# A change to a kernel

A Trainium2 kernel in Tile. Each change is traced through the code before it is run; then its result is given, and at the end why.

## The inputs

From the reference program:

~~~python
D_MODEL = 1024
BATCH = 1
SEQ = 128
DEPTH = 2
DEC_BATCH = 1
DEC_SEQ = 512
PAST_LEN = 128
GRID_W = 64
Q_BLOCK = 128
HEAD_DIM = 64
GA_HEADS = 8
GA_KV_HEADS = 2
NA_HEADS = 8
NA_WIN_ROWS = 8
NA_WIN_COLS = 16
SSM_WIDTH = 512
SSM_GROUP_CH = 16
SSM_GROUPS = SSM_WIDTH // SSM_GROUP_CH
SSM_STATE = 64
D_FF = 2816
N_BRANCH = 3
ROPE_THETA = 10000.0
EPS = 1e-6
STEP_MIN = 1e-3
STEP_MAX = 1e-1
GA_Q_W = GA_HEADS * HEAD_DIM
GA_KV_W = GA_KV_HEADS * HEAD_DIM
NA_W = NA_HEADS * HEAD_DIM
IN_SPLITS = (GA_Q_W, GA_KV_W, GA_KV_W, SSM_WIDTH, NA_W, NA_W, NA_W, N_BRANCH * D_MODEL)
IN_WIDTH = GA_Q_W + 2 * GA_KV_W + SSM_WIDTH + 3 * NA_W + N_BRANCH * D_MODEL
kernel_name = 'hybrid_flow_trunk_step'
~~~

The reference program's inputs, by name, type and shape:

~~~text
x_prompt: float32 [1, 128, 1024]
x_sample: float32 [1, 512, 1024]
c: float32 [1, 1024]
cache_ga_k: float32 [1, 2, 128, 2, 64]
cache_ga_v: float32 [1, 2, 128, 2, 64]
cache_na_k: float32 [1, 2, 128, 8, 64]
cache_na_v: float32 [1, 2, 128, 8, 64]
state_ssm_re: float32 [1, 2, 2, 32, 64]
state_ssm_im: float32 [1, 2, 2, 32, 64]
c_ctx: float32 [1024]
w_mod: float32 [2, 1024, 6144]
b_mod: float32 [2, 6144]
norm_g: float32 [2, 4, 1024]
w_in: float32 [2, 1024, 5888]
qk_norm_g: float32 [2, 2, 64]
na_rpb: float32 [2, 8, 15, 31]
ssm_lam_re: float32 [2, 2, 32, 64]
ssm_lam_im: float32 [2, 2, 32, 64]
ssm_log_step: float32 [2, 2, 32]
ssm_b_re: float32 [2, 2, 32, 64, 16]
ssm_b_im: float32 [2, 2, 32, 64, 16]
ssm_c_re: float32 [2, 2, 32, 16, 64]
ssm_c_im: float32 [2, 2, 32, 16, 64]
ssm_d: float32 [2, 512]
w_glu: float32 [2, 512, 512]
w_br_a: float32 [2, 512, 1024]
w_br_b: float32 [2, 512, 1024]
w_br_c: float32 [2, 512, 1024]
w_out: float32 [2, 1024, 1024]
w_up: float32 [2, 1024, 5632]
conv_w: float32 [2, 3, 5632]
conv_b: float32 [2, 5632]
w_down: float32 [2, 2816, 1024]
~~~

## The kernel

This version passes the check below. Parts that the changes do not touch are left out, as marked.

~~~python
from contextlib import ExitStack
import numpy as np
import concourse.bass as bass
import concourse.tile as tile
from concourse import mybir
from concourse.masks import make_identity
F = mybir.dt.float32
R = mybir.dt.float32r
I32 = mybir.dt.int32
ALU = mybir.AluOpType
AF = mybir.ActivationFunctionType
AX = mybir.AxisListType
NL = 2
D = 1024
NT = 640
HA = 384
EPS = 1e-6
NFF = 22
CP = 643
MAGIC = 12582912.0
INV_2PI = 0.15915494309189535
PI_C1 = 6.28125
PI_C2 = 0.0019350051879882812
PI_C3 = 3.019916050561733e-07
HALF_PI = 1.5707963267948966
PI_MAX = 3.1415925
RSQ_C = float(2.0 ** -64.5 / 2.0886)
HALVES = ((0, HA), (HA, NT - HA))
B_LRE, B_LIM, B_LST, B_H0, B_SD, B_CW, B_CB, B_BM, B_NG, NBLOB = (
    0, 64, 128, 192, 256, 260, 392, 436, 484, 516)
AHEAD = (14, 12)
EARLY = (4, 2)
HALF_U = (0, 4)
HALF_UP = 5
KEEP = {8: 7, NFF: 3}
GROUPS = {8: ((0, 1), (2,), (3, 4)), NFF: ((0, 1, 2), (3, 4))}
ORDER = {8: (range(8), range(1, 8), (1, 2, 7, 6, 5, 4, 3, 0)), NFF: (range(NFF), range(NFF - 1, -1, -1))}
NCH = NL * (134 + sum(k - n for k, n in KEEP.items()))
class Trunk:
    def __init__(self, tc, A, O):
        self.tc, self.nc, self.A, self.O = tc, tc.nc, A, O
        self.held, self.place = {}, {}
        self.keys, self.kept = [], {}
    def top(self):
        return self.tc.high_priority()
    def run_all(self, gen):
        for _ in gen:
            pass
    def weave(self, gen, bg, rate):
        due = 0.0
        for _ in gen:
            due += rate
            while due >= 1.0:
                next(bg, None)
                due -= 1.0
            yield
        yield from bg
    def ps(self):
        self.n_ps += 1
        if self.n_ps % 3 == 0 and not self.apart:
            return self.m1()
        return self.p_mm.tile([128, 512], F, tag="mm", name="mm", bufs=2)
    def m1(self):
        return self.p_m1.tile([128, 512], F, tag="m1", name="m1")
    def tq(self):
        return self.p_tq.tile([128, 512], F, tag="tq", name="tq")
    def px(self):
        return self.p_mx.tile([128, 512], F, tag="mx", name="mx")
    def tp(self, name="tp"):
        return self.p_tp.tile([128, 512], F, tag="tp", name=name)
    def tt(self, out, a, b, op):
        return self.nc.vector.tensor_tensor(out=out, in0=a, in1=b, op=op)
    def mul(self, out, a, b):
        self.tt(out, a, b, ALU.mult)
    def add(self, out, a, b):
        self.tt(out, a, b, ALU.add)
    def sub(self, out, a, b):
        return self.tt(out, a, b, ALU.subtract)
    def ts(self, out, a, s1, op0, s2=None, op1=None):
        if op1 is None:
            self.nc.vector.tensor_scalar(out=out, in0=a, scalar1=s1, scalar2=None, op0=op0)
        else:
            self.nc.vector.tensor_scalar(out=out, in0=a, scalar1=s1, scalar2=s2, op0=op0, op1=op1)
    def stt(self, out, a, s, b, op0, op1):
        self.nc.vector.scalar_tensor_tensor(out=out, in0=a, scalar=s, in1=b, op0=op0, op1=op1)
    def cpy(self, out, a):
        self.nc.vector.tensor_copy(out=out, in_=a)
    def act(self, out, a, func=AF.Copy, scale=None, bias=None, accum=None):
        kw = {}
        if scale is not None:
            kw["scale"] = scale
        if bias is not None:
            kw["bias"] = bias
        if accum is not None:
            kw["accum_out"] = accum
        return self.nc.scalar.activation(out=out, in_=a, func=func, **kw)
    def memset(self, out, value):
        self.nc.vector.memset(out, value)
    def dma(self, out, in_):
        return self.nc.sync.dma_start(out=out, in_=in_)
    def st(self, shape, tag):
        return self.p_st.tile(shape, F, tag=tag, name=tag)
    def split(self, hi, lo, src, scale=None):
        if scale is None:
            return self.act(hi, src), self.sub(lo, src, hi.bitcast(F))
        else:
            self.act(hi, src, scale=scale)
            self.stt(lo, src, scale, hi.bitcast(F), ALU.mult, ALU.subtract)
    def rsqrt(self, ss, n, count, tag):
        ms, y, t = (self.st([128, n], f"rs{x}{tag}") for x in "myt")
        self.ts(ms, ss, 1.0 / count, ALU.mult, EPS, ALU.add)
        self.nc.vector.tensor_scalar(
            out=t.bitcast(I32), in0=ms.bitcast(I32), scalar1=1, scalar2=0x7FFFFFFF,
            op0=ALU.logical_shift_right, op1=ALU.bitwise_xor)
        self.ts(y, t, RSQ_C, ALU.mult)
        for _ in range(3):
            self.stt(t, y, -0.5, y, ALU.mult, ALU.mult)
            self.mul(t, t, ms)
            self.stt(y, t, 1.5, y, ALU.add, ALU.mult)
        return y
    def ws_init(self):
        self.third = None
        self.n_load = self.n_prep = self.n_use = 0
        self.raw_t, self.hl_t = {}, {}
    def ws_load(self, upto):
        while self.n_load < min(upto, NCH):
            if self.n_load in self.hl_t:
                self.n_load += 1
                continue
            pool = self.p_raw
            if self.third is not None and self.n_load % 3 == 2:
                pool = self.third
            t = pool.tile([128, 1024], F, tag="raw", name="raw")
            self.last_ws = self.dma(t, self.A["wst"][self.n_load])
            self.raw_t[self.n_load] = t
            self.n_load += 1
    def ws_prep(self, upto):
        while self.n_prep < min(upto, NCH):
            i = self.n_prep
            self.ws_load(i + 1)
            if i not in self.hl_t:
                if i in self.place:
                    hi, lo = self.place.pop(i)
                else:
                    hi = self.p_hi.tile([128, 1024], R, tag="hi", name="hi")
                    lo = self.p_lo.tile([128, 1024], R, tag="lo", name="lo")
# ... lines 147 to 153 left out
    def ws_early(self, first, n, pool):
        for i in range(first, first + n):
            raw = self.p_raw.tile([128, 1024], F, tag="raw", name="raw")
            self.dma(raw, self.A["wst"][i])
            self.hl_t[i] = [pool.tile([128, 1024], R, tag=f"{x}{i % 2}", name=f"e{x}") for x in ("hi", "lo")]
            self.split(*self.hl_t[i], raw)
    def ws_next(self, *key):
        i = self.n_use
        self.keys.append(key)
        with self.top():
            self.ws_prep(i + 3)
            self.ws_load(i + 5)
        self.n_use += 1
        return self.hl_t.pop(i)
    def w_view(self, K, *key):
        return [t.rearrange("p (k c) -> p k c", k=K) for t in self.ws_next(*key)]
    def w_pair(self, *key):
        t2 = [t.rearrange("p (j k c) -> p j k c", j=2, k=4) for t in self.ws_next(*key)]
        return [[t[:, j] for t in t2] for j in range(2)]
    def mm(self, out, lhsT, rhs, start, stop):
        return self.nc.tensor.matmul(out=out, lhsT=lhsT, rhs=rhs, start=start, stop=stop)
    def transpose(self, out, in_):
        return self.nc.tensor.transpose(out, in_, self.ident)
    def fm_half(self, out, w, a, K, c, n):
        wh, wl = w
        for k in range(K):
            ah, al = (x[:, c:c + n] for x in a(k))
            self.mm(out, wh[:, k, :], ah, k == 0, False)
            self.mm(out, wh[:, k, :], al, False, False)
            self.last_mm = self.mm(out, wl[:, k, :], ah, False, k == K - 1)
    def fm_quarters(self, items):
        banks = (self.ps(), self.ps(), self.ps(), self.tq())
        W = [self.w_view(8, *key) for key, _ in items]
# ... lines 187 to 199 left out
    def fm_run(self, items, skew=0):
        order = [(i, hf) for hf in range(2) for i in range(skew)]
        order += [(i, hf) for i in range(skew, len(items)) for hf in range(2)]
        W, hs = {}, self.h
        for i, hf in order:
            key, evac = items[i]
            if i not in W:
# ... lines 207 to 215 left out
    def tm_run(self, name, l, kper, n, evac):
        outs = [self.px() if t < 2 else self.ps() for t in range(5)]
        for k0 in range(0, 8, kper):
            hi, lo = self.w_view(kper, name, l, k0 // kper)
            for j in range(kper):
                k = k0 + j
                for t, o in enumerate(outs):
                    a = slice(t * 128, t * 128 + 128)
                    self.mm(o[:, :n], self.h[0][:, k, a], hi[:, j, :], k == 0, False)
                    self.mm(o[:, :n], self.h[0][:, k, a], lo[:, j, :], False, False)
# ... lines 226 to 230 left out
    def run(self):
        with ExitStack() as es:
# ... lines 233 to 240 left out
            self.p_lo = self.pool(es, "lo", 3)
            self.p_h = self.pool(es, "h")
            self.p_s = self.pool(es, "slots")
            self.extra()
            self.setup()
            for l in range(NL):
                self.mixer(l)
                self.mix_out(l)
                self.ffn(l)
            self.es_skew.close()
            self.es_x.close()
    def extra(self):
        es = self.es_x = ExitStack()
        self.p_mx = self.pool(es, "mx", 2, space=bass.MemoryType.PSUM)
        self.p_tq = self.pool(es, "tq", space=bass.MemoryType.PSUM)
        self.p_m1 = self.pool(es, "m1", space=bass.MemoryType.PSUM)
        self.apart = False
    def pool(self, es, name, bufs=1, **kw):
        return es.enter_context(self.tc.tile_pool(name=name, bufs=bufs, **kw))
    def scratch(self):
        return self.p_d.tile([128, 1024], F, tag="scratch", name="scratch")
    def slot_m(self, dt=F):
        return self.p_s.tile([128, 8, NT], dt, tag="m", name="m")
    def slot_a(self, shape, dt=F):
        return self.p_s.tile(shape, dt, tag="a", name="a")
    def slot_v(self):
        return self.p_s.tile([128, 6, NT], F, tag="v", name="v")
    def alloc_h(self):
        self.h = [self.p_h.tile([128, 8, NT], R, tag=f"h{i}", name="h") for i in range(2)]
    def setup(self):
        nc, A, c = self.nc, self.A, self.p_c
        dt = lambda shape, name: self.p_d.tile(shape, F, name=name)
# ... lines 273 to 283 left out
        cc = c.tile([128, 16], F, name="cc")
        self.dma(cc, A["cc"])
        self.sgn = c.tile([128, 1], F, name="sgn")
        self.dmask = c.tile([128, 16], F, name="dmask")
        self.ident = c.tile([128, 128], F, name="ident")
# ... lines 289 to 291 left out
        self.scv = c.tile([128, 8, 32], F, name="scv")
# ... lines 293 to 297 left out
        with ExitStack() as es:
# ... lines 299 to 301 left out
            def load(i):
                vec, half = i % 2, i // 2
                t = pool.tile([128, 8, 512], F, tag="wm", name="wm", bufs=3)
                src = A["wmod"][0, vec].rearrange("k p c -> p k c")
                for k in (0, 4):
                    self.first = self.dma(t[:, k:k + 4], src[:, k:k + 4, half * 512:half * 512 + 512])
                wm.append(t)
            self.load_blob(0)
            self.dma(self.sgn, A["sgn"])
            self.dma(self.dmask, A["dmask"])
            self.es_pre = ExitStack()
            self.p_s5 = self.pool(self.es_pre, "s5pre", side="right")
            pre = self.s5_bases(0)
            next(pre)
# ... lines 316 to 326 left out
            def unit(i):
                acc = accs[i] = self.px()
                for k in range(8):
                    for q in range(4):
                        self.mm(acc[32 * q:32 * q + 32, 0:128], self.scv[:, k, :],
                                wm[i][:, k, q * 128:q * 128 + 128], k == 0, k == 7)
            def columns(i):
                self.mod_columns(0, i % 2, accs[i], 128, slice(4 * (i // 2), 4 * (i // 2) + 4), pool)
            for t in range(5):
                self.act(junk[:, 0:D], xs[:, t], AF.Square, accum=ss[:, t:t + 1])
            rs = self.rsqrt(ss, 5, D, "5")
            for t in range(5):
                self.ts(xs[:, t], xs[:, t], rs[:, t:t + 1], ALU.mult)
                for q in range(2):
# ... lines 341 to 348 left out
                    else:
                        self.act(o, v)
            def hidden(c0, c1, k):
                r = slice(c0, c0 + c1)
                for s, q in ((0, slice(0, 128)), (1, slice(max(c0, 128), c0 + c1))):
                    if s or c0 == 0:
                        sh, gsc = (self.modc[0][:, i, s, k:k + 1] for i in range(2))
                        x, hi = xT[:, k, q], self.h[0][:, k, q]
                        if c0:
                            self.act(x, x, AF.Identity, scale=gsc, bias=sh)
                            continue
                        y = self.act(hi, x, AF.Identity, scale=gsc, bias=sh)
                        self.ts(x, x, gsc, ALU.mult, sh, ALU.add)
                if c0:
                    y = self.act(self.h[0][:, k, r], xT[:, k, r])
                return y, self.sub(self.h[1][:, k, r], xT[:, k, r], self.h[0][:, k, r].bitcast(F))
            after = [turned]
            for half in range(2):
                with ExitStack() as order:
                    for x in after:
                        order.enter_context(self.tc.issue_after(x.ins))
                    for i in (2 * half, 2 * half + 1):
                        unit(i)
                    for i in (2 * half, 2 * half + 1):
                        columns(i)
                if half == 0:
                    self.ws_prep(2)
                for c0, c1 in HALVES:
                    for k in range(4 * half, 4 * half + 4):
                        after = hidden(c0, c1, k)
                with self.tc.issue_after(after[1].ins):
                    for _ in range(4 if half == 0 else 12):
# ... lines 381 to 385 left out
    def load_blob(self, l):
        t = self.p_c.tile([128, NBLOB], F, tag=f"blob{l}", name=f"blob{l}")
        self.dma(t, self.A["blob"][l])
        self.blob[l] = t
        self.modc[l] = self.p_c.tile([128, 6, 2, 8], F, tag=f"modc{l}", name=f"modc{l}")
    def mod_columns(self, l, vec, acc, n, kb, pool):
        sb = pool.tile([128, 128], F, tag="ad", name="adsb")
        self.act(sb, acc[:, :n])
        self.transpose(acc[:, 256:384], sb)
        self.mod_store(l, vec, acc, n, kb)
    def mod_store(self, l, vec, acc, n, kb):
        nb = n // 128
        src = acc[:, 256:256 + n].rearrange("p (b q r) -> p b q r", b=nb, r=32)[:, :, :, 0:2]
        dst = self.modc[l][:, vec, :, kb].rearrange("p s (q b) -> p b q s", b=nb)
        col = lambda c0: (self.blob[l][:, c0:c0 + 8][:, kb].rearrange("p (q b) -> p b q", b=nb)
                          .unsqueeze(3).to_broadcast([128, nb, 4, 2]))
        self.add(dst, src, col(B_BM + vec * 8))
        if vec in (1, 4):
            self.ts(dst, dst, 1.0, ALU.add)
            self.mul(dst, dst, col(B_NG + 8 * (0 if vec == 1 else 2)))
    def adaln(self, todo, pool, bank, size, bufs):
# ... lines 407 to 409 left out
        def load():
            i = next(chunks, None)
            if i is not None:
                raws.append(pool.tile([128, 1024], F, tag="ar", name="ar", bufs=bufs))
                self.dma(raws[-1], self.A["wmod"][i])
        for _ in range(bufs - size):
            load()
        for l, v, ks in groups:
            for _ in ks:
                load()
                yield
            ts = [(k, raws.pop(0)) for k in ks]
            acc = bank()
            with self.top(), ExitStack() as es:
                es.enter_context(self.tc.issue_after(self.last_mm.ins))
                for i, (k, t) in enumerate(ts[-1:] + ts[:-1]):
                    for q in range(4):
                        x = self.mm(acc[32 * q:32 * q + 32, 0:256], self.scv[:, k, :], t[:, q * 256:q * 256 + 256],
                                    i == 0, i == len(ks) - 1)
                    if i == 0:
                        es.enter_context(self.tc.issue_after(x.ins))
                if ks[0] == 0:
                    part = pool.tile([128, 256], F, tag="ap", name="ap")
# ... lines 433 to 437 left out
            if v in (2, 5):
                gb = pool.tile([128, 1024], F, tag="ar", name="gb", bufs=bufs)[:, 0:512].rearrange("p (j c) -> p j c", j=2)
# ... lines 440 to 445 left out
            for c in (0, 128):
                self.transpose(acc[:, 256 + c:384 + c], part[:, c:c + 128])
            self.mod_store(l, v, acc, 256, slice(0, 8))
    def norm_in(self, t, xt, xn, rs, l, which):
        self.act(xn, xt, scale=rs)
        s = 0 if t == 0 else 1
        sh, gsc = (self.modc[l][:, 3 * which + i, s, :] for i in range(2))
        h32 = self.p_t.tile([128, 8, 128], F, tag="h32", name="h32", bufs=2)
# ... lines 454 to 468 left out
    def tails(self, outs, xt, nxt):
        n, cp = len(outs), {}
        ss = self.st([128, 3, 2], "ss1")
        with self.top():
            for i, (t, o) in enumerate(outs.items()):
                cp[t] = self.p_t.tile([128, D], F, tag="cp", name="cp", bufs=3)
                for hf in range(2):
                    c = slice(hf * 512, hf * 512 + 512)
                    junk = self.p_t.tile([128, 512], F, tag="jk", name="jk")
                    self.act(junk, o[hf], AF.Square, accum=ss[:, i, hf:hf + 1])
                    self.mul(cp[t][:, c], o[hf], self.gg[0 if t == 0 else 1][:, c])
        s2, s3 = self.st([128, 3], "ss2"), self.st([128, 3], "ss3")
        self.add(s2[:, :n], ss[:, :n, 0], ss[:, :n, 1])
        rs = self.rsqrt(s2[:, :n], n, D, "1")
        for i, t in enumerate(outs):
            if nxt is None:
                for hf in range(2):
                    c = slice(hf * 512, hf * 512 + 512)
                    self.stt(xt[t][:, c], cp[t][:, c], rs[:, i:i + 1], xt[t][:, c], ALU.mult, ALU.add)
                    self.dma(self.O["y"][t][:, c], xt[t][:, c])
            else:
                self.stt(xt[t], cp[t], rs[:, i:i + 1], xt[t], ALU.mult, ALU.add)
                self.dma(self.xd[t], xt[t])
                self.act(cp[t], xt[t], AF.Square, accum=s3[:, i:i + 1])
        if nxt is not None:
            rs = self.rsqrt(s3[:, :n], n, D, "1")
            for i, t in enumerate(outs):
                self.mark = self.norm_in(t, xt[t], cp[t], rs[:, i:i + 1], *nxt)
    def tok_down(self, name, l, K, src, tiles, outs, order, last):
        parts, order = {}, list(order)
        def tiles_of(k):
            return (0, 1, 2) if K == 8 and k == 0 and tiles == (0, 1) else tiles
        def prep(i):
            if i < len(order):
                k = order[i]
                ts = tiles_of(k)
                c0, n = ts[0] * 128, len(ts) * 128
                hi = self.p_sp.tile([128, HA], R, tag="sph", name="sph")
                lo = self.p_sp.tile([128, HA], R, tag="spl", name="spl")
                s, sc = src(k, c0, n)
                self.split(hi[:, :n], lo[:, :n], s, sc)
                parts[k] = hi, lo
        def flags(t):
            self.n_mm[t] = self.n_mm.get(t, 0) + 1
            return self.n_mm[t] == 1, self.n_mm[t] == K
        n_end = len(order) - 2 * last
        prep(0)
        for i, k in enumerate(order[:n_end]):
            prep(i + 1)
            if k in self.kept:
                hi, lo = self.kept[k]
            else:
                hi, lo = self.ws_next(name, l, k)
                if tiles[0] == 0 and k >= K - KEEP[K]:
                    self.kept[k] = hi, lo
            ph, pl = parts.pop(k)
            with ExitStack() as es:
                if K == 8 and tiles[0] == 3 and i == 6:
                    es.enter_context(self.tc.issue_after(self.turned.ins))
                ts = tiles_of(k)
                for t in ts:
                    a = slice((t - ts[0]) * 128, (t - ts[0] + 1) * 128)
                    first, final = flags(t)
                    for o, c in zip(outs[t], (slice(0, 512), slice(512, 1024))):
                        self.mm(o, ph[:, a], hi[:, c], first, False)
                        self.mm(o, ph[:, a], lo[:, c], False, False)
                    for o, c in zip(outs[t], (slice(0, 512), slice(512, 1024))):
                        self.mm(o, pl[:, a], hi[:, c], False, final)
            yield
        if last:
            ops = []
            for i, k in enumerate(order[n_end:]):
                prep(n_end + i)
                ops.append((*self.ws_next(name, l, k), *parts.pop(k)))
            with ExitStack() as es:
                for t in tiles:
                    a = slice((t - tiles[0]) * 128, (t - tiles[0] + 1) * 128)
                    for o, c in zip(outs[t], (slice(0, 512), slice(512, 1024))):
                        for n, (hi, lo, ph, pl) in enumerate(ops):
                            self.mm(o, ph[:, a], hi[:, c], False, False)
                            self.mm(o, ph[:, a], lo[:, c], False, False)
                            x = self.mm(o, pl[:, a], hi[:, c], False, n == len(ops) - 1)
                        es.enter_context(self.tc.issue_after(x.ins))
    def out_phase(self, name, K, src, l, which, nxt):
        if which == 0:
            room = [self.slot_a([128, 5, 1024], R), self.p_s.tile([128, 3, 1024], R, tag="v", name="keep")]
            room = [r[:, i] for r in room for i in range(r.shape[1])]
            self.place = {self.n_use + 3 + i: room[2 * i:2 * i + 2] for i in range(4)}
        self.es_skew = ExitStack()
        self.p_sp = self.pool(self.es_skew, "sp", 2 if nxt else 3, side="right")
        if nxt is None:
            self.p_raw = self.pool(self.es_skew, "rawl", 4, side="right")
        else:
            p_skew = self.pool(self.es_skew, "skew", side="right")
            if K == NFF:
                self.third = self.pool(self.es_skew, "third", side="right")
            first = self.n_use + 2 * K - KEEP[K]
            ahead = {8: (1, 3), NFF: (8, 12)}[K]
        with ExitStack() as es:
            self.p_t = self.pool(es, "tail", side="right")
            self.gg = [self.p_t.tile([128, D], F, tag=f"gg{s}", name="gg") for s in range(2)]
            xsrc = [self.A["x"][t] for t in range(5)] if (l, which) == (0, 0) else self.xd
            if nxt is not None:
                self.alloc_h()
            self.kept, self.n_mm, outs = {}, {}, {}
            for tiles, order in zip(GROUPS[K], ORDER[K]):
                ps, px, tq = self.ps, self.px, self.tq
# ... lines 576 to 578 left out
                    banks = {0: (ps, ps, ps, px, px, tq), 3: (ps, ps, ps, px)}
                b = [f() for f in banks[tiles[0]]]
                for i in range(len(b) // 2):
                    outs[tiles[0] + i] = b[2 * i:2 * i + 2]
                xt = {t: self.p_t.tile([128, D], F, tag="x", name="xt", bufs=3) for t in tiles}
                last = nxt is None and tiles[0] == 3
                for i, _ in enumerate(self.tok_down(name, l, K, src, tiles, outs, order, last)):
                    with self.tc.issue_after(self.last_ws.ins):
                        if tiles[0] == 0 and i in (1, 2):
                            self.dma(self.gg[i - 1], self.ggd[l][which][i - 1].to_broadcast([128, D]))
                        if i == {0: 4, 2: 0, 3: 0}[tiles[0]]:
                            for t in tiles:
                                self.dma(xt[t], xsrc[t])
                    if nxt is not None and tiles[0] == 0 and i in ahead:
                        self.ws_early(first + ahead.index(i), 1, p_skew)
                for ts in [tiles] if nxt is not None else [(t,) for t in tiles]:
                    self.tails({t: outs[t] for t in ts}, xt, nxt)
                if tiles[-1] == 2 and nxt is not None:
                    self.held = {i: self.mark for i in range(first, first + 8)}
            self.third = None
    def mixer(self, l):
        with ExitStack() as ey:
            p_y = self.pool(ey, "y")
            with ExitStack() as ek, ExitStack() as ec:
                p_z = self.pool(ek, "z")
                zt = p_z.tile([128, 5, NT], F, tag="zt", name="zt")
                va = p_z.tile([128, 6, 128], F, tag="va", name="va")
                HS = self.slot_a([128, 82, 2, 32])
                U = self.slot_v().rearrange("p a (b c) -> p a b c", c=80) if l else self.U0
                self.run_all(self.zu(l, U))
                if l:
                    self.es_skew.close()
                with self.top():
                    self.s5_sums(l, U, HS)
                if l == 0:
                    with ExitStack() as et:
                        self.run_all(self.s5_taps(0, self.tq, self.pool(et, "taps", side="right")))
                    self.es_pre.close()
                p_k = self.pool(ek, "kst")
                p_q = self.pool(ek, "ga")
                with ExitStack() as eb:
                    p_b = self.pool(eb, "s5b", side="right")
                    with self.top():
                        self.s5_scan(l, p_z, HS)
# ... lines 623 to 641 left out
                with ExitStack() as eg:
                    G = self.glu(l, self.pool(eg, "gelu", side="right"))
# ... lines 644 to 647 left out
            with ExitStack() as en:
                p_na = self.pool(en, "na")
                self.VN = self.p_s.tile([128, 6, 512], F, tag="v", name="vn")
# ... lines 651 to 653 left out
    def dense_gqa(self, l, G):
        yield from self.br(l, 1, lambda k: (G[:, 0, k], G[:, 1, k]))
        self.Ga = self.slot_a([128, 8, NT])
        for j in range(8):
            self.dma(self.Ga[:, j], self.gd[0][j])
    def gates(self, l, pool):
        items = []
        for b, js in ((1, range(8)), (0, range(8)), (2, range(EARLY[l]))):
            for j in js:
                def evac(half, ps, c, n, b=b, j=j):
                    if b == 1:
                        self.act(self.M[:, j, c:c + n], ps, AF.Tanh, scale=0.5)
                        return
                    t = pool.tile([128, n], F, tag=f"gst{half}", name="gst")
                    self.act(t, ps, AF.Tanh, scale=0.5)
                    self.dma(self.gd[b][j][:, c:c + n], t)
                items.append((("gate", l, b, j), evac))
        return self.fm_run(items)
    def mix_out(self, l):
        M = self.M
        self.out_phase("w_out", 8, lambda k, c, n: (M[:, k, c:c + n], 0.5), l, 0, (l, 1))
    def zu(self, l, U):
        items = self.zu_items(l, U)
        if l == 0:
            yield from self.zu0
            items = items[2:]
        yield from self.fm_run(items, HALF_U[l])
    def zu_items(self, l, U):
        items = []
        for j in range(4):
            def evac(half, ps, c, n, j=j):
                u = U[:, j]
                self.act(u[:, :, c // 8:(c + n) // 8].rearrange("p t c -> p c t"),
                         ps.rearrange("p (c t) -> p c t", t=8))
                if half == 1:
                    self.dma(self.ud[j].rearrange("t p c -> p t c"), u)
            items.append((("zu", l, j), evac))
        return items
    def zqkv(self, l, zt, va):
        def copy(t, dst, src):
            if t % 2:
                self.cpy(dst, src)
            else:
                self.act(dst, src)
        def ev_q(t, o):
            copy(t, zt[:, t, 0:512], o)
        def ev_kv(t, o):
            self.act(zt[:, t, 512:640], o[:, 0:128])
            copy(t, va[:, t], o[:, 128:256])
            if t == 0:
                self.dma(self.O["ga_v"][l], va[:, 0])
        self.dma(va[:, 5], self.A["cva"][l])
        return self.tm_run("zq", l, 2, 512, ev_q), self.tm_run("zkv", l, 4, 256, ev_kv)
    def nv(self, l, VN):
        def evac(t, o):
            self.act(VN[:, t], o)
            if t == 0:
                self.dma(self.O["na_v"][l], VN[:, 0])
        self.dma(VN[:, 5], self.A["cvn"][l])
        return self.tm_run("nv", l, 2, 512, evac)
    def gate(self, l, b, dst, js=range(8)):
        items = []
        for j in js:
            def evac(half, ps, c, n, j=j):
                self.act(dst[:, j, c:c + n], ps, AF.Tanh, scale=0.5)
            items.append((("gate", l, b, j), evac))
        return self.fm_run(items)
    def br(self, l, b, y, G=None):
        M = self.M
# ... lines 723 to 737 left out
    def scores(self, out, q, k, klo, qv, kv):
        self.mm(out, qv(q), kv(k), True, False)
        self.mm(out, qv(q), kv(klo), False, True)
    def transpose_P(self, parts, pool, npt):
        pt = []
        for g in range(0, len(parts), 4):
            n = len(parts[g:g + 4])
            tp = self.tp("PT")
            for i, x in enumerate(parts[g:g + 4]):
                self.transpose(tp[:, i * 128:i * 128 + 128], x)
            sb = pool.tile([128, 512], F, tag="PT", name="PT", bufs=npt)
            self.act(sb[:, :n * 128], tp[:, :n * 128])
            pt.extend(sb[:, i * 128:i * 128 + 128] for i in range(n))
        return pt
    def softmax(self, P, src, nk):
        m, sm, r = (self.st([128, 2], x) for x in ("mx", "sm", "rc"))
        for hh in range(2):
            c = slice(hh, hh + 1)
            wide = len(src[hh].shape) == 3
            self.nc.vector.tensor_reduce(out=m[:, c], in_=src[hh], axis=AX.XY if wide else AX.X, op=ALU.max, negate=True)
            o = P[:, hh, :nk]
            self.act(o.rearrange("p (b c) -> p b c", b=2) if wide else o, src[hh], AF.Exp, bias=m[:, c],
                     accum=sm[:, c])
            self.nc.vector.reciprocal(out=r[:, c], in_=sm[:, c])
            self.ts(P[:, hh, :nk], P[:, hh, :nk], r[:, c], ALU.mult)
    def pv(self, o, units, v):
        with ExitStack() as es:
            first = True
            for u in range(len(units) - 1, -1, -1):
                tiles, pt = units[u]
                n = len(tiles)
                for i in range(n - 1, -1, -1):
                    for hh in range(2):
# ... lines 771 to 776 left out
    def gqa(self, pool, p_sc, zt, va):
        for p in range(4):
            q = self.stack(pool, zt, p)
            for t in (1, 2, 3, 4, 0):
                self.gqa_unit(pool, p_sc, p, t, q, va)
                yield
    def gqa_prep(self, l, pool, p_y, zt):
        nc, A = self.nc, self.A
        tab = p_y.tile([128, 5, 512], F, tag="y1", name="ropes")
        jk = tab[:, 3:5].rearrange("p a b -> p (a b)")[:, 0:NT]
        rope = tab[:, 0].rearrange("p (s t d) -> p s t d", s=2, t=4)
        GC, GS = (tab[:, i].rearrange("p (t q d) -> p t q d", t=4, q=2) for i in (1, 2))
# ... lines 789 to 792 left out
        kst = self.kst = pool.tile([128, 4, 768], R, tag="kst", name="kst")
# ... lines 794 to 824 left out
        for b, c, n in b:
            for kv in range(2):
                r = slice(kv * 64, kv * 64 + 64)
                for o in (0, 64):
                    hi, lo = (kst[o:o + 64, i + kv, c:c + n] for i in (0, 2))
                    self.act(hi, b[r, :n])
                    self.sub(lo, b[r, :n], hi.bitcast(F))
        hi, lo = (kst[:, i:i + 2, 640:768] for i in (0, 2))
        self.act(hi, ck2)
        self.sub(lo, ck2, hi.bitcast(F))
        self.ya = p_y.tile([128, 4, NT], F, tag="y1", name="ya")
    def transposed(self, zt, c0, bank):
        b = []
        for ts in ((0, 1, 2, 3), (4,)):
            b.append(bank())
            for t in ts:
                self.transpose(b[-1][:, (t % 4) * 128:(t % 4 + 1) * 128], zt[:, t, c0:c0 + 128])
        return (b[0], 0, 512), (b[1], 512, 128)
    def stack(self, pool, zt, p):
        q = pool.tile([128, 2, NT], R, tag="qst", name="qst")
        r0 = 64 * (p // 2)
        for b, c, n in self.transposed(zt, p * 128, self.tp):
            for hh in range(2):
                r = slice(hh * 64, hh * 64 + 64)
                hi, lo = slice(r0, r0 + 64), slice(64 - r0, 128 - r0)
                self.act(q[hi, hh, c:c + n], b[r, :n], scale=0.125)
                self.stt(q[lo, hh, c:c + n], b[r, :n], 0.125, q[hi, hh, c:c + n].bitcast(F), ALU.mult, ALU.subtract)
        return q
    def gqa_unit(self, pool, p_sc, p, t, q, va):
# ... lines 854 to 858 left out
        for hh in range(2):
            sc.append(p_sc.tile([128, 1024], F, tag="sc", name="sc"))
            for a, c0, n in ((0, 128, 320), (512, 448, 320)) if t else ((0, 0, 128),):
                self.scores(sc[hh][:, a:a + n], q[:, hh], k, klo, qv, lambda x: x[:, c0:c0 + n])
        P = pool.tile([128, 2, 640], F, tag="P", name="P", bufs=2)
        self.softmax(P, [x.rearrange("p (b c) -> p b c", b=2)[:, :, :320] if t else x[:, :128] for x in sc], nk)
# ... lines 865 to 869 left out
    def neighbourhood(self, l, p_na, p_y, Ga):
        ops = self.na_operands(0, p_na)
        self.nmask = p_na.tile([128, 2, 256], F, tag="nmask", name="nmask")
        self.dma(self.nmask, self.A["nmask"])
        yield from self.na_proj(l, 0, ops)
        ya = self.na_parts(1, p_na)
        for p in range(4):
            self.split(*ya(p), self.ya[:, p])
        yc = p_y.tile([128, 4, NT], F, tag="y1", name="yc")
        self.na_pair(p_na, yc, 0, ops)
        yield from self.br(l, 0, ya, Ga)
        Gc = self.slot_a([128, 8, NT])
# ... lines 882 to 884 left out
        for p, js in ((1, ()), (2, late[:2]), (3, late[2:])):
            ops = self.na_operands(p, p_na)
            yield from self.na_proj(l, p, ops)
            self.na_pair(p_na, yc, p, ops)
            yield from self.gate(l, 2, Gc, js)
        ycr = self.na_parts(0, p_na)
# ... lines 891 to 893 left out
    def na_pair(self, pool, yc, p, ops):
        q, kk, bias, _, _ = ops
        due = []
        for b in (4, 0, 1, 2, 3):
# ... lines 898 to 900 left out
            def kv(x):
                if b == 3:
                    return x[:, 128:896].rearrange("p (u v) -> p u v", v=128)[:, 0::2, :]
                c0 = (128, 256, 512, 0, 0)[b]
                return x[:, c0:c0 + nk]
            P = pool.tile([128, 2, 384], F, tag="P", name="Pn", bufs=2)
# ... lines 907 to 935 left out
    def na_bias(self, l):
        rp = self.A["rpbp"]
        td = self.scratch().rearrange("p c -> (p c)")[0:122880].rearrange("(q h k) -> q h k", h=8, k=480)
        for q0, n, o in ((0, 8, 8), (8, 8, -16), (16, 16, 0)):
            src = bass.AP(tensor=rp.tensor, offset=rp[l].offset + 23 + o, ap=[[64, 120], [-1, n], [1, 32]])
            self.dma(td[q0:q0 + n].rearrange("q h (d k) -> (h d) q k", k=32), src)
        for kind in range(2):
            for part in range(2):
                q0 = 16 + part * 8 if kind == 0 else 8 - part * 8
                t8 = td[q0:q0 + 8, :, 224:480]
                src = bass.AP(tensor=t8.tensor, offset=t8.offset, ap=[[480, 64], [-32, 8], [1, 256]])
                self.dma(self.bx[kind][part * 64:part * 64 + 64].rearrange("(r q) h k -> (q h) r k", r=8), src)
    def na_tiles(self, i, pool, dt=R):
        return (pool.tile([128, 4992], R, tag=f"set{i}", name="set"),
                pool.tile([128, 1408], dt, tag=f"sf{i}", name="sf"))
    def na_operands(self, p, pool):
        t, f = self.na_tiles(p % 2, pool, F)
        kk = t[:, 0:3584].rearrange("p (i c) -> p i c", i=4)
        q = [t[:, 3584 + i * 704:4288 + i * 704] for i in range(2)]
        ck2 = f[:, 1024:1280].rearrange("p (h k) -> p h k", h=2)
        return q, kk, f[:, 0:1024].rearrange("p (h i k) -> p h i k", h=2, i=2), ck2, f[:, 1280:1408]
    def na_parts(self, i, pool):
        t, f = (x[:, :n].rearrange("p (i k c) -> p i k c", i=2, c=NT)
                for x, n in zip(self.na_tiles(i, pool), (3840, 1280)))
        return lambda k: [t[:, i, k] if k < 3 else f[:, i, 0] for i in range(2)]
    def na_proj(self, l, p, ops):
        q, kk, bias, ck2, kc = ops
        for hh in range(2):
# ... lines 964 to 967 left out
        def evac_q(half, ps, c, n):
            for hh in range(2):
                r, o = slice(hh * 64, hh * 64 + 64), slice(64 - hh * 64, 128 - hh * 64)
                for s, w, d in ((0, n, c), (128, 64, NT))[:2 - half]:
                    src, hi = ps[r, s:s + w], q[hh][r, d:d + w]
                    self.act(hi, src, scale=0.125)
                    self.stt(q[hh][o, d:d + w], src, 0.125, hi.bitcast(F), ALU.mult, ALU.subtract)
# ... lines 975 to 992 left out
    def s5_params(self, l, pool):
        nc, blob = self.nc, self.blob[l]
        lre, lim, lst = (blob[:, o:o + 64] for o in (B_LRE, B_LIM, B_LST))
        tmp = pool.tile([128, 11, 64], F, tag="tmp", name="s5t")
# ... lines 997 to 1001 left out
        PW = pool.tile([128, 2, 9, 64], F, tag="PW", name="PW")
# ... lines 1003 to 1017 left out
        W = pool.tile([128, 4, 64], F, tag="W", name="W")
# ... lines 1019 to 1041 left out
        A8 = self.p_c.tile([128, 3, 32], F, tag=f"A8{l}", name="A8")
# ... lines 1043 to 1047 left out
    def s5_bbar(self, sp, blk, pool):
        W = self.w4.rearrange("p i (d g) -> p i d g", d=2)
        wv = lambda i: W[:, i, :, blk * 8:blk * 8 + 8].unsqueeze(3).to_broadcast([128, 2, 8, 16])
        x = pool.tile([128, 2, 8, 16], F, tag="bx", name="bx")
        out = []
        for n, (a, b, op) in enumerate(((0, 3, ALU.add), (2, 1, ALU.subtract))):
            o = pool.tile([128, 2, 8, 16], F, tag=f"bS{n}", name="bS")
            self.mul(o, wv(a), sp[:, n])
            self.mul(x, wv(b), sp[:, 1 - n])
            self.tt(o, o, x, op)
            out.append(o)
        return out
    def pw_view(self, ri, d, g0, n, ks):
        v = self.pw[:, ri, ks, d * 32 + g0:d * 32 + g0 + n].rearrange("p k g -> p g k")
        return v.unsqueeze(3).to_broadcast(list(v.shape) + [16])
    def s5_bases(self, l):
# ... lines 1064 to 1067 left out
        for blk in range(4):
            sps.append(pool.tile([128, 2, 2, 8, 16], F, tag="s5p", name="s5p", bufs=2))
# ... lines 1070 to 1073 left out
        for blk in range(4):
            sp = sps[blk]
            bS, bSp = self.s5_bbar(sp, blk, pool)
            bz = pool.tile([128, 2, 4, 2, 32], F, tag=f"bz{blk}", name="bz")
# ... lines 1078 to 1082 left out
            for d in range(2):
                for hf in range(2):
# ... lines 1085 to 1089 left out
                    BT = pool.tile([128, 512], F, tag="BT", name="BT", bufs=2)
# ... lines 1091 to 1093 left out
    def s5_product(self, pool, blk, d, hf, n, ks, r, im, room=None):
        gs = slice(hf * 4, hf * 4 + 4)
        t2 = pool.tile([128, 4, 9, 16], F, tag="pr2", name="pr2")[:, :, 0:n]
        o = (room or pool).tile([128, 4, 9, 16], F, tag="pr", name="pr", bufs=2)[:, :, 0:n]
        bc = lambda x: x[:, d, gs].unsqueeze(2).to_broadcast([128, 4, n, 16])
        self.mul(o, self.pw_view(0, d, blk * 8 + hf * 4, 4, ks), bc(r))
        self.mul(t2, self.pw_view(1, d, blk * 8 + hf * 4, 4, ks), bc(im))
        self.add(o, o, t2)
        return o
    def s5_taps(self, l, bank, room):
        pool = self.p_s5
        for blk in range(4):
            sp = pool.tile([128, 2, 2, 8, 16], F, tag="s5p", name="s5p", bufs=2)
            self.dma(sp.rearrange("p a d g h -> p (a d g h)"), self.A["s5p"][l, blk][:, 512:1024])
            cS = pool.tile([128, 2, 2, 8, 16], F, tag="cS", name="cS")
# ... lines 1109 to 1111 left out
            for d in range(2):
                for hf in range(2):
                    ks = slice(0, 9) if d == 0 else slice(8, None, -1)
                    CL = self.s5_product(pool, blk, d, hf, 9, ks, cS[:, 0], cS[:, 1], d and room).rearrange("p g k h -> p g (k h)")
# ... lines 1116 to 1128 left out
            Kc = pool.tile([128, 15, 16], F, tag="Kc", name="Kc")
# ... lines 1130 to 1138 left out
    def s5_pre(self, l, es, bank):
        self.p_s5 = self.pool(es, "s5pre", side="right")
        room = self.pool(es, "taps", side="right")
        yield from self.s5_bases(l)
        yield from self.s5_taps(l, bank, room)
    def u_load(self, U, blk, g0=0, n=8):
        src = self.ud[blk].rearrange("t (h g) c -> (t h) g c", g=8)
        self.dma(U, src[:, g0:g0 + n])
        return U
    def s5_sums(self, l, us, HS):
        self.memset(HS[:, 0], 0.0)
        self.cpy(HS[:, 17].rearrange("p r g -> p (r g)"), self.blob[l][:, B_H0:B_H0 + 64])
        bts = self.p_s.tile([128, 10, 4, 128], F, tag="m", name="bts")
        for i in range(0, 16, 2):
            blk, d = i // 4, i // 2 % 2
            if i % 4 == 0:
                U = self.u_load(us[:, 4 + blk % 2], blk)
            E = []
# ... lines 1157 to 1182 left out
    def s5_scan(self, l, pool, HS):
        a8 = self.a8[l]
        for s in range(64):
            n = 2 if s < 16 else 1
            cur, nxt = (HS[:, s + o::17][:, :2] if n == 2 else HS[:, s + 17 + o:s + 18 + o] for o in (0, 1))
            x, y = (pool.tile([128, 2, 2, 32], F, tag="sx", name="sx", bufs=2)[:, :n] for _ in range(2))
            self.mul(x, cur, a8[:, 0].unsqueeze(1).unsqueeze(1).to_broadcast([128, n, 2, 32]))
            self.mul(y, cur[:, :, ::-1], a8[:, 1:3].unsqueeze(1).to_broadcast([128, n, 2, 32]))
            self.add(nxt, nxt, x)
            self.add(nxt, nxt, y)
    def s5_states(self, blk, hf, pool, HS):
        HK = pool.tile([128, 2, 2, 2, 80], F, tag="HK", name="HK", bufs=2)
# ... lines 1195 to 1209 left out
    def s5_out(self, l, pool, HS):
        ring = self.slot_v().rearrange("p a b -> p (a b)")
        for blk in range(4):
            md = self.md[blk].rearrange("t h g c -> (t h) g c")
            dst = self.yd[blk].rearrange("t (h g) c -> (t h) g c", g=8)
            for hf in range(2):
                CL = [ring[:, 1152 * hf + 576 * d:1152 * hf + 576 * d + 576] for d in range(2)]
                for d in range(2):
                    self.dma(CL[d], self.cd[blk][d][:, hf])
                CL = [x.rearrange("p (g c) -> p g c", g=4) for x in CL]
                Mt = ring[:, 2304 + 512 * hf:2816 + 512 * hf].rearrange("p (g c) -> p g c", g=4)
                self.dma(Mt, md[:, hf * 4:hf * 4 + 4])
                U = self.u_load(pool.tile([128, 4, 80], F, tag="U", name="U", bufs=2), blk, hf * 4, 4)
                HK = self.s5_states(blk, hf, pool, HS)
# ... lines 1224 to 1229 left out
                ys = pool.tile([128, 320], F, tag="ys", name="ys", bufs=2)
                q = pool.tile([128, 320], F, tag="ys", name="q", bufs=2)
# ... lines 1232 to 1239 left out
    def natural(self, y, c=0, n=NT):
        return y.rearrange("p (t c) -> p c t", t=8)[:, c // 8:(c + n) // 8]
    def glu(self, l, pool):
        yp = self.slot_v()[:, 0:4]
        G = self.slot_a([128, 2, 4, NT], R)
# ... lines 1245 to 1251 left out
        for c, n in HALVES:
            for j in range(4):
                ps = self.ps()
                with self.top():
                    self.fm_half(ps[:, :n], w[j], lambda k: (G[:, 0, k], G[:, 1, k]), 4, c, n)
                    th = pool.tile([128, HA], F, tag="th", name="ths", bufs=2)[:, :n]
# ... lines 1258 to 1264 left out
    def ffn(self, l):
# ... lines 1266 to 1271 left out
        with ExitStack() as es:
# ... lines 1273 to 1277 left out
            for i in range(3):
                us.append(p_u.tile([128, CP], F, tag=f"u{i}", name="u"))
# ... lines 1280 to 1299 left out
        last = l + 1 == NL
        self.out_phase("w_down", NFF, lambda k, c, n: (f(k)[:, c:c + n], None), l, 1, None if last else (l + 1, 0))
    def up_phase(self, l, f, us, pool, blob, ahead):
        items = []
        for i in range(2 * NFF):
            j, g = divmod(i, 2)
            ci = j + NFF * g
            def evac(half, ps, c, n, i=i, ci=ci, g=g, j=j):
# ... lines 1308 to 1313 left out
                cv = pool.tile([128, CP], F, tag=f"c{g}{j % 2}", name="c")
# ... lines 1315 to 1329 left out
PERM = np.arange(512).reshape(8, 8, 8).transpose(1, 0, 2).reshape(-1)
SWAP = np.arange(512).reshape(4, 8, 16).transpose(0, 2, 1).reshape(-1)
OUTS = {"y": (5, 128, 1024), "ga_k": (2, 128, 128), "ga_v": (2, 128, 128), "na_kt": (2, 4, 128, 128),
        "na_v": (2, 128, 512), "ssm": (2, 128, 64)}
INS = {"x": (5, 128, 1024), "cc": (128, 16), "wmod": (NL, 6, 8, 128, 1024), "gb": (NL, 2, 128, 2, 256),
# ... lines 1335 to 1337 left out
def rope_tables():
    t = np.arange(512)
    pos = np.stack([t // 64, t % 64]).astype(np.float32)
    inv = (np.float32(10000.0) ** (-np.arange(16, dtype=np.float32) / np.float32(16))).astype(np.float32)
    ang = pos[:, :, None] * inv
    cos, sin = np.cos(ang).astype(np.float32), np.sin(ang).astype(np.float32)
    c, s = np.zeros((2, 512, 2, 2, 16), np.float32)
    for a in range(2):
        for f in range(2):
            c[:, a, f], s[:, a, f] = cos[a], sin[a] * (2 * f - 1)
    return np.stack([v.reshape(512, 64)[PERM].reshape(4, 128, 64) for v in (c, s)]).transpose(2, 0, 1, 3)
def na_mask():
    m = np.full((128, 2, 8, 32), -1e30, np.float32)
    for p in range(128):
        part, c = divmod(p, 64)
        first = part * 8 + c % 8
        m[p, 0, :, first:first + 16] = 0
        m[p, 1, :, 16 - 16 * part:32 - 16 * part] = 0
    return m.reshape(128, 2, 256)
def fm(w):
    return w.reshape(-1, 128, w.shape[1]).transpose(1, 0, 2).reshape(128, -1)
# ... lines 1359 to 1363 left out
        c0, c1, n = {"zq": (0, 512, 256), "zkv": (512, 768, 512), "nv": (2304, 2816, 256)}[name]
# ... lines 1365 to 1381 left out
def lay_out(inputs, keys):
    f = lambda k: np.asarray(inputs[k])
    A = {}
# ... lines 1385 to 1424 left out
    A["dmask"] = np.tile(np.eye(16, dtype=np.float32), (8, 1))
    return {k: np.ascontiguousarray(v) for k, v in A.items()}
def kernel(**inputs):
# ... lines 1428 to 1430 left out
    A = {k: nc.dram_tensor(f"in_{k}", v, F, kind="ExternalInput").ap() for k, v in INS.items()}
    O = {k: nc.dram_tensor(f"out_{k}", v, F, kind="ExternalOutput").ap() for k, v in OUTS.items()}
# ... lines 1433 to 1447 left out
~~~

## The check

Each version is built for the chip and then run in the instruction-level simulator with its race detector on. The run must end, and the outputs must be finite and agree with the reference within bounds. A version can fail by a data race, a semaphore race, a deadlock, NaN or inf, wrong values, a read of memory that it has not written, or a refusal by the build. The simulator fills memory that was never written with NaN and refuses most reads of bytes that still belong to an earlier tile. Tile gives a tile its slot at its first write; tiles of one tag take their slots in the order in which the code first writes them, while other ready work may be reordered; a deadlock over slots is found when the kernel is built. The race detector takes semaphore waits and drains, with what follows from them, as order. Queue order serves between TensorE's matmuls and transposes, except in the row-tile case below; on another engine it does not order a compute instruction's write after an earlier compute instruction's read, whatever the distance. It also counts as data races, when nothing orders them, two engines on one PSUM bank and 32-partition quadrant, reads included; two matmuls from different row tiles of one tiling mode into one bank and quadrant; and two Pool instructions in which different Q7 cores both read or both write the same 16 partitions, the cores being counted from each operand's start partition. A wait on an engine's compute instruction covers its earlier compute instructions. Most reads of SBUF or PSUM bytes last written under another tensor's name are refused, padding included.

## Change 1, to the kernel above

~~~diff
--- before.py
+++ after.py
@@ -482,8 +482,8 @@
         rs = self.rsqrt(s2[:, :n], n, D, "1")
         for i, t in enumerate(outs):
             if nxt is None:
-                for hf in range(2):
-                    c = slice(hf * 512, hf * 512 + 512)
+                for c0, c1 in ((0, 512), (512, 1024)) if t < 4 else ((0, 512), (512, 768), (768, 1024)):
+                    c = slice(c0, c1)
                     self.stt(xt[t][:, c], cp[t][:, c], rs[:, i:i + 1], xt[t][:, c], ALU.mult, ALU.add)
                     self.dma(self.O["y"][t][:, c], xt[t][:, c])
             else:
@@ -511,7 +511,7 @@
         def flags(t):
             self.n_mm[t] = self.n_mm.get(t, 0) + 1
             return self.n_mm[t] == 1, self.n_mm[t] == K
-        n_end = len(order) - 2 * last
+        n_end = len(order) - (KEEP[K] + 1) * last
         prep(0)
         for i, k in enumerate(order[:n_end]):
             prep(i + 1)
@@ -539,7 +539,8 @@
             ops = []
             for i, k in enumerate(order[n_end:]):
                 prep(n_end + i)
-                ops.append((*self.ws_next(name, l, k), *parts.pop(k)))
+                w = self.kept[k] if k in self.kept else self.ws_next(name, l, k)
+                ops.append((*w, *parts.pop(k)))
             with ExitStack() as es:
                 for t in tiles:
                     a = slice((t - tiles[0]) * 128, (t - tiles[0] + 1) * 128)
@@ -555,9 +556,12 @@
             room = [r[:, i] for r in room for i in range(r.shape[1])]
             self.place = {self.n_use + 3 + i: room[2 * i:2 * i + 2] for i in range(4)}
         self.es_skew = ExitStack()
-        self.p_sp = self.pool(self.es_skew, "sp", 2 if nxt else 3, side="right")
+        self.p_sp = self.pool(self.es_skew, "sp", 2 if nxt else KEEP[K] + 2, side="right")
         if nxt is None:
             self.p_raw = self.pool(self.es_skew, "rawl", 4, side="right")
+            room = [self.p_h.tile([128, 5, 1024], R, tag=f"h{i}", name="keep") for i in range(2)]
+            for i in range(KEEP[K]):
+                self.place[self.n_use + K - KEEP[K] + i] = [r[:, i] for r in room]
         else:
             p_skew = self.pool(self.es_skew, "skew", side="right")
             if K == NFF:
@@ -582,6 +586,8 @@
                     outs[tiles[0] + i] = b[2 * i:2 * i + 2]
                 xt = {t: self.p_t.tile([128, D], F, tag="x", name="xt", bufs=3) for t in tiles}
                 last = nxt is None and tiles[0] == 3
+                if last:
+                    order = (*range(K - KEEP[K] - 1, -1, -1), *range(K - KEEP[K], K))
                 for i, _ in enumerate(self.tok_down(name, l, K, src, tiles, outs, order, last)):
                     with self.tc.issue_after(self.last_ws.ins):
                         if tiles[0] == 0 and i in (1, 2):
~~~

### Trace

1. Hunks in order.
 - `tails`: with `nxt is None`, tile 4 stores y in three column pieces (0:512, 512:768, 768:1024). It touches `xt`, `cp` and `O["y"][4]`.
 - `tok_down`: `n_end` goes from 20 to 22 - 4 = 18 when `last`.
 - `tok_down` tail: weights come from `self.kept[k]` if present, else from `ws_next`.
 - `out_phase`: `sp` bufs go from 3 to 5 for the last call. Two tiles `keep` are made in `p_h` under tags `h0` and `h1`, and `self.place` gets three entries.
 - `out_phase` loop: when `last`, `order` becomes 18..0, then 19, 20, 21.

2. When does the new path run? `nxt` is None only in `ffn(1)`, with K = 22 and KEEP = 3. The groups are (0,1,2) and (3,4). `last` needs `tiles[0] == 3`, so it holds in the second group alone.

3. Tail pieces. For t = 3 the pieces are the old ones. For t = 4 the three pieces cover 0..1024 once, without overlap. Each `stt` writes `xt[t][:, c]` and the DMA reads that same slice, so Tile orders the pair. `cp[t]` was fully written by the two `self.mul` calls. All operands are SBUF fp32 on VectorE. This closes.

4. Are all K contributions summed exactly once for tiles 3 and 4? The loop takes `order[:18]` = 18, 17, ..., 1. The tail takes `order[18:]` = 0, 19, 20, 21. That is 22 distinct k. `flags(3)` gives `first` at count 1 (k = 18, first product into each bank) and never `final`, since the count stops at 18. The tail passes start False throughout and stop at `n == len(ops) - 1` = 3. For each bank it issues 4 × 3 = 12 matmuls. The Trainium skill says only the group's first matmul should clear the written bits, and that holds here. Products hi·ph, lo·ph and hi·pl are all present, and only the summation order changes.

5. Do the weight stream and its keys still line up? First group: `ws_next` runs for k = 0..21, 22 chunks, and stores `kept` for 19, 20, 21. Second group: the loop calls `ws_next` for 18..1 (18 chunks, none in `kept`) and the tail calls it for 0. That is 41 chunks with key order 0..21, 18..0. Before, 21, 20 and 19 came from `kept` and 18..0 from the stream, so the sequence is identical. `NCH`, which counts K - KEEP = 19 for the second pass, is unchanged. The last index is still NCH - 1.

6. Placement indices. At the call, with N = `self.n_use` as the first w_down chunk, entries are N+19, N+20, N+21, which are k = 19, 20, 21 of the first group. Could they have been prepared already? `ws_next` at i prepares below i+3, so about N+2 at most; N+19 is prepared while N+17 is fetched. `self.place` is a dict whose earlier entries were popped by `hi, lo = self.place.pop(i)`. Each new entry is a two-item list: `room[0][:, i]` for hi and `room[1][:, i]` for lo, each [128, 1024] R. The split's lines are partly left out, but the same pop receives such views from the `which == 0` case.

7. Do tags `h0`/`h1` clash with live data? The old `h` tiles are [128, 8, 640] at 4 bytes = 20480 B; `keep` is [128, 5, 1024] = 20480 B, so the slot does not grow. The old tiles were created by `alloc_h` in `mix_out(1)`, whose readers in `up_phase` precede `out_phase`. With `nxt is None`, `alloc_h` is skipped and `norm_in` never runs, so nothing printed later names `self.h`. The first write of `keep` waits for the old tile's release, which depends on matmuls earlier in the program that wait on none of this. Only rows 0..2 are read, and exactly those are written, under the name `keep`. Rows 3 and 4 are neither written nor read.

8. Could holding the three kept pairs to the end starve `hi`/`lo`? They no longer sit in those pools. Previously k = 19..21 occupied three slots of each until the second group began; now every pool pair is consumed by its own stream step. In the tail only k = 0 takes a pool pair. No slot wait closes on a later instruction there.

9. Are five `sp` slots enough? At loop trip i = 17, `prep(18)` writes k = 0. The tail then runs `prep(18)` again, overwriting `parts[0]` with a fresh tile, then `prep(19)`, `prep(20)`, `prep(21)`. Written order from there: k=1, k=0 (dropped copy), k=0, 19, 20, 21. The four live ones are the last four. The sixth allocation needs one slot back. Either k=1's, whose matmuls precede the tail, or the dropped copy's, which has no reader, serves. Tail matmuls need four simultaneously, and five exist. The first trips have two live tiles. No deadlock arises.

10. Does the source f(k) survive for k = 19..21 until the end? The body of `f` is left out. In this phase the new placement goes only to `p_h`; the `which == 0` branch that takes slots `a` and `v` is not entered. Nothing printed writes another tile over f during the second group, so reading it later is safe on the printed lines.

11. Space. `sp` has two tags of 384 × 4 = 1536 B. Three bufs cost 9216 B, five cost 15360 B, growth 6144 B. The full total cannot be formed, but the layer-0 call of the same phase can be compared. There: `sp` 6144, `skew` four tags × 4096 = 16384, `third` 4096, sum 26624, plus `h32` at 2 × 4096 = 8192 in `tail`, giving 34816. The last call: 15360 + `rawl` 4 × 4096 = 16384, sum 31744, with no `h32`. It is 3072 B below the layer-0 call; `tail` otherwise has the same tags `gg`, `x`, `cp` and `jk`. The surrounding pools in `ffn` are partly left out, yet nothing printed suggests a larger set at layer 1.

12. Engines and banks. Tiles 3 and 4 still use two banks each. Tails read a bank after its last matmul through Tile's tracked dependency; the `issue_after` chain per bank pair is unaltered. TensorE operands remain R tiles in SBUF with partitions from 0.

13. Weighing: no step leaves a fault. The riskiest new access is the write of `keep` into the slots of `h0`/`h1`. It is closed by equal sizes, by the skipped `alloc_h`, and by the release wait on the `up_phase` readers. Remaining doubt is the unseen parts of `ffn`, for space and for f's placement. The forecast is that the version passes.

Verdict before the run: it passes the check (chance of passing: 88 in 100).

### Result

The version passed the check. It also gave the right result on a Trainium2 chip.

## Why change 1 passed

A near version deadlocked:

~~~text
DeadlockException: Deadlock detected!
Tile hi_24710 (needed by I-24712, InstActivation from kernel.py::96) is waiting for a slot of tag 'hi' (without tag= or offset=, a tile's tag is its name) of pool 'hi' (bufs=3); all of that tag's slots are held by hi_24626, hi_24654, hi_24682.
Tile raw_24866 (needed by I-24867, InstDMACopy from kernel.py::100) is waiting for a slot of tag 'raw' (without tag= or offset=, a tile's tag is its name) of pool 'rawl' (bufs=4); all of that tag's slots are held by raw_24658, raw_24686, raw_24714, raw_24738.
[cut]
~~~

From that version to this one:

~~~diff
--- before.py
+++ after.py
@@ -560,4 +560,7 @@
         if nxt is None:
             self.p_raw = self.pool(self.es_skew, "rawl", 4, side="right")
+            room = [self.p_h.tile([128, 5, 1024], R, tag=f"h{i}", name="keep") for i in range(2)]
+            for i in range(KEEP[K]):
+                self.place[self.n_use + K - KEEP[K] + i] = [r[:, i] for r in room]
         else:
             p_skew = self.pool(self.es_skew, "skew", side="right")
~~~

The new `order` moves k = 19, 20, 21 to the end of the second group, so the pairs that the first group stored in `self.kept` must live through the whole streamed run 18 to 0. The `hi` pool has three slots, as the message prints, and `KEEP[NFF]` is 3. Left in that pool, the kept pairs would fill it while the next streamed pair waited. Their matmuls in the tail come only after that stream.

The near version shows this. It lacks the `keep` tiles and the `self.place` entries, and its message says that hi_24710 waits for a slot of `hi` held by hi_24626, hi_24654 and hi_24682. Those are likely the pairs of k = 19, 20, 21. Raw tiles then back up in `rawl`, whose four slots are all held, likely because their splits cannot run.

`self.place[self.n_use + K - KEEP[K] + i] = [r[:, i] for r in room]` sends exactly those three pairs to `h0` and `h1`, so the streamed pairs have the pool to themselves. In the earlier kernel the descending order used 21, 20, 19 first, which freed the slots at once. The rule comes from the code and the message: a slot is reused only after its tile's last reader.

The trace in hindsight. The forecast was right. Steps 7 and 8 decided it: the kept pairs leave the stream's pools, and the borrowed tiles are free and of equal size, 20480 B each. Step 8 did not say that without the placement the new order would fill all three slots for good.

Step 9 is false in "the dropped copy's, which has no reader": `self.sub(lo, src, hi.bitcast(F))` reads its `hi`; only matmuls skip it. Step 6's "about N+2 at most" is a true bound but loose by one: the call before the phase has i = N-1 and `ws_prep(i + 3)` stops at index N+1. Step 12's "`issue_after` chain per bank pair" is false in the pair: `es.enter_context(self.tc.issue_after(x.ins))` stands inside the loop over `o, c`, so the chain runs per bank.

Steps 10 and 11 rested on left-out lines for `f` and the outer pools; the build and the check settle both.

To carry over. When a change moves the use of retained tiles from the start of a later pass to its end, count the slots they hold in the pool that the pass streams through, and check that they have been placed elsewhere before the first streamed tile needs a slot.
